# A change to a kernel

A Trainium2 kernel in raw Bass. Each change is traced through the code before it is run; then its result is given, and at the end why.

## The inputs

From the reference program:

~~~python
D_MODEL = 1024
BATCH = 1
SEQ = 256
DEPTH = 2
HEAD_DIM = 64
NSA_HEADS = 8
NSA_KV_HEADS = 2
NSA_GROUP = NSA_HEADS // NSA_KV_HEADS
MOBA_HEADS = 8
MIX_WIDTH = (NSA_HEADS + MOBA_HEADS) * HEAD_DIM
ROT_DIM = HEAD_DIM // 4
ROPE_THETA = 500000.0
CMP_LEN = 32
CMP_STRIDE = 16
CMP_HIDDEN = 256
SLC_BLOCK = 64
SLC_TOPN = 16
WINDOW = 512
MOBA_BLOCK = 256
MOBA_TOPK = 3
Q_BLOCK = 128
SLC_CHUNK = 128
MOBA_CHUNK = 32
D_FF = 2816
EPS = 1e-6
NEG = -1e30
FORCE_BONUS = 1e4
NSA_Q_COLS = NSA_HEADS * HEAD_DIM
NSA_KV_COLS = 3 * 2 * NSA_KV_HEADS * HEAD_DIM
NSA_GATE_COLS = NSA_HEADS * 3
MOBA_COLS = 3 * MOBA_HEADS * HEAD_DIM
IN_COLS = NSA_Q_COLS + NSA_KV_COLS + NSA_GATE_COLS + MOBA_COLS
RW_HEADS = 8
RW_HEAD_DIM = 64
RW_WIDTH = RW_HEADS * RW_HEAD_DIM
RW_DECAY_RANK = 64
RW_ICLR_RANK = 64
RW_GATE_RANK = 128
RW_COLS = 3 * RW_WIDTH + RW_DECAY_RANK + RW_ICLR_RANK + RW_GATE_RANK
RW_GN_EPS = 64e-5
RET_HEADS = 4
RET_QK_DIM = 64
RET_V_DIM = 128
RET_CHUNK = 128
def setup_inputs(seed=0):
    out = dict(first_inputs(seed))
    for name, value in second_inputs(seed + 1).items():
        if name != "x":
            out[name + "_2"] = value
    return out
def setup_inputs(seed=0):
    import zlib
    import numpy as np
    out = dict(_drawn_inputs(seed))
    spreads = {}
    factors = {'norm_ffn1': 3.579,
     'norm_mix': 4.318,
     'pos_ck': 8.0,
     'norm_ffn2': 4.128,
     'rw_w_up_2': 8.0,
     'rw_a0_2': 6.018,
     'rw_k_k_2': 4.867,
     'rw_k_a_2': 4.236,
     'rw_lnx_g_2': 5.402,
     'rw_lnx_b_2': 8.0,
     'sg_ln_g_2': 6.443,
     'sg_ln_b_2': 23.897,
     'ffn_conv_b_2': 4.942,
     'sg_b_2': 3.03}
    for name, (base, spread) in spreads.items():
        noise = np.random.default_rng([zlib.crc32(name.encode()), seed]).standard_normal(out[name].shape)
        drawn = base * np.exp(spread * noise) if base else spread * noise
        out[name] = __import__('jax').numpy.asarray(drawn.astype(out[name].dtype))
    for name, factor in factors.items():
        out[name] = (out[name] * factor).astype(out[name].dtype)
    return out
~~~

## The kernel

This version passes the check below. Parts that the changes do not touch are left out, as marked.

~~~python
from collections import Counter
from contextlib import ExitStack
import concourse.bass as bass
import numpy as np
from concourse import mybir
F32 = mybir.dt.float32
ALU = mybir.AluOpType
ACT = mybir.ActivationFunctionType
AX = mybir.AxisListType.X
P = 128
D = 1024
KT = D // P
S = 256
NT = S // P
DEPTH = 2
D_FF = 2816
# ... lines 17 to 19 left out
NH = 8
# ... lines 21 to 32 left out
FF_W = 2 * P
N_CHUNK = D_FF // FF_W
# ... lines 35 to 37 left out
    half = ROT // 2
# ... lines 39 to 65 left out
def plain(ap):
    return ap.bitcast(F32)
def matmul3(pe, out, lhs, rhs, start, stop):
    pe.matmul(out, lhs[0], rhs[0], start=start, stop=False)
    pe.matmul(out, lhs[0], rhs[1], start=False, stop=False)
    return pe.matmul(out, lhs[1], rhs[0], start=False, stop=stop)
def matmul_halves(pe, out, lhs, rhs, **kind):
    for rows in (slice(0, DH), slice(DH, P)):
        last = pe.matmul(out[rows], lhs[:, rows], rhs, **kind)
    return last
class Chip:
    pass
def load_gain(sp, c, gain, gain_loaded):
    sp.dma_start(c.gain, gain.unsqueeze(0).to_broadcast([P, D])).then_inc(gain_loaded, 16)
# ... lines 80 to 88 stand in the diff
        act.activation(c.h[:, t, cols], c.x[:, t, cols], ACT.Square, accum_out=c.stat[:, n:n + 1]).then_inc(s["sumsq_ready"], 1)
    act.wait_ge(s["sum_ready"], n0["sum_ready"] + t + 1)
    act.activation(c.stat[:, 6 + t:7 + t], c.stat[:, 4 + t:5 + t], ACT.Sqrt, bias=c.eps, scale=1.0 / D
                   ).then_inc(s["root_ready"], 1)
def inverse_root(dve, c, ph, t):
    s, n0 = ph.s, ph.n0
# ... lines 95 to 100 left out
def norm_vector(dve, c, ph, t):
# ... lines 102 to 104 left out
    for half in range(2):
        cols = slice(half * D // 2, (half + 1) * D // 2)
        dve.scalar_tensor_tensor(c.h[:, t, cols], c.x[:, t, cols], c.stat[:, 4 + t:5 + t], c.gain[:, cols],
                                 ALU.mult, ALU.mult).then_inc(ph.s["h_ready"], 1)
def keep_clock(pe, c, n):
# ... lines 110 to 124 stand in the diff
    return {n: stack.enter_context(nc.semaphore(f"{phase}_{n}")) for n in names.split()}
# ... lines 126 to 138 stand in the diff
NORM_COUNTS = dict(sumsq_ready=4, sum_ready=2, root_ready=2, rstd_ready=2, h_ready=4, turned=4, hT_high=4, hT_ready=4)
class Phase:
    prev = nxt = start = final = tables = None
    def __init__(self, nc, phase, names, same_as=None):
        if same_as:
            self.stack, self.s, self.n0 = None, same_as.s, same_as.n0 + same_as.counts
# ... lines 145 to 150 stand in the diff
    nums = [x.num for ph in phases for x in ph.s.values()]
    nc.all_engine_barrier(sems_to_clear=range(min(nums), max(nums) + 1))
    for ph in phases:
        if ph.stack:
            ph.stack.close()
class FfnMemory:
    def __init__(self, at, name, place):
        part = KT * FF_W
        def block(kind, col):
            return at(f"{name}_{kind}_{col}", col, [P, part], F32R if "split" in kind else F32)[:]
        self.hT = at(f"{name}_hT_split", place["hT"], [P, 2, KT, S], F32R)
        self.act = at(f"{name}_act_split", place["act"], [P, 2, 2, 2, S], F32R)
        self.arrived = [[block(f"arrived_gate_up{slot}", col) for col in cols] for slot, cols in enumerate(place["arrived"])]
# ... lines 164 to 168 left out
def blocks(first, *shape):
    width = KT * FF_W
    if not shape:
# ... lines 172 to 181 stand in the diff
    def split(tensor, part, slot):
        return tuple((tensor[slot][lo][part] if part < 2 else tensor[lo][slot]).rearrange(
            "p (k n) -> p k n", k=KT if part < 2 else 2) for lo in range(2))
    w = [[split(mem.parts if part < 2 else mem.down_parts, part, slot) for slot in range(2)] for part in range(3)]
    hT = (hT_parts[:, 0], hT_parts[:, 1])
    act_high, act_low = act_parts[:, 0], act_parts[:, 1]
    acts = c.work[:, 0:4 * S].rearrange("p (s f n) -> p s f n", s=2, f=2)
    if conv is not None:
# ... lines 190 to 200 left out
    def arrived(part, slot):
        return mem.arrived_down if part == 2 else mem.arrived[slot][part]
    def flat(a):
        return a.rearrange("p k n -> p (k n)")
    def sync(sp):
        def load_gu(i, slot, reuse):
            if reuse:
                sp.wait_ge(s["gu_split"], n0["gu_split"] + i * 2 - 2)
# ... lines 209 to 211 left out
        def load_down(i, slot, reuse):
            if reuse:
                sp.wait_ge(s["down_split"], n0["down_split"] + i)
            sp.dma_start(arrived(2, slot), weights[bass.ds(i * (3 * P) + 2 * P, P), :]).then_inc(s["down"], 16)
        def load_taps(i, slot, reuse):
            if conv is not None:
                if reuse:
                    sp.wait_ge(s["act_ready"], n0["act_ready"] + i * 2 - 2)
                sp.dma_start(taps[:, slot], conv[bass.ds(i * P, P), :]).then_inc(taps_loaded[slot], 16)
# ... lines 221 to 245 left out
    def scalar(act):
        def high_part(i, slot, n_loads, reuse, part):
            act.wait_ge(s[gu_loaded[part][slot]], n0[gu_loaded[part][slot]] + n_loads)
            if reuse:
                act.wait_ge(s["hidden_ready"], n0["hidden_ready"] + i * 2 - 2)
            act.activation(flat(w[part][slot][0]), arrived(part, slot), ACT.Copy).then_inc(s["gu_high"], 1)
        def high_gu(i, slot, n_loads, reuse):
            for part in range(2):
                high_part(i, slot, n_loads, reuse, part)
        def high_down(i, slot, reuse):
            act.wait_ge(s["down"], n0["down"] + i * 16 + 16)
# ... lines 257 to 262 stand in the diff
                act.activation(acts[:, slot, f], c.ps[2 * slot + f][:, 0:S], ACT.Silu).then_inc(s["silu_ready"], 1)
        def newest_tap(i, slot, n_loads):
            act.wait_ge(taps_loaded[slot], n_loads)
            for f in range(2):
                act.wait_ge(s["hidden_ready"], n0["hidden_ready"] + i * 2 + f + 1)
# ... lines 268 to 271 left out
        def silu_tapped(i, slot):
            for f in range(2):
                act.wait_ge(s["tapped"], n0["tapped"] + i * 2 + f + 1)
                act.activation(acts[:, slot, f], conv_buf[:, slot, f, 0], ACT.Silu).then_inc(s["silu_ready"], 1)
        def step(i, slot, n_loads, reuse_down):
# ... lines 277 to 280 left out
            else:
# ... lines 282 to 284 left out
                high_gu(i, slot, n_loads, True)
        if ph.prev:
            ph.prev.free_parts(act)
            high_part(0, 0, 16, False, 0)
# ... lines 289 to 302 stand in the diff
            step(i * 2 + LOOP0, 1, i * 16 + 32, True)
            step(i * 2 + LOOP0 + 1, 0, i * 16 + 48, True)
        last_load = 16 * (N_CHUNK // 2)
        if conv is None:
# ... lines 307 to 313 left out
            newest_tap(LAST, 0, last_load + 16)
            silu_tapped(LAST, 0)
    def low_part(dve, i, slot, part):
# ... lines 317 to 325 stand in the diff
            for part in range(2):
                low_part(dve, i, slot, part)
        def low_down(i, slot):
            dve.wait_ge(s["down_high"], n0["down_high"] + i + 1)
            high, low = w[2][slot]
            dve.tensor_tensor(flat(low), arrived(2, slot), plain(flat(high)), ALU.subtract).then_inc(s["down_split"], 1)
        def older_taps(i, slot):
            for f in range(2):
                dve.wait_ge(s["started"], n0["started"] + i * 2 + f + 1)
                for shift in (1, 2):
                    if shift == 2:
                        dve.wait_ge(s["tap_step"], n0["tap_step"] + i * 2 + f + 1)
# ... lines 338 to 341 left out
                    last.then_inc(s["tap_step"] if shift == 1 else s["tapped"], 1)
        def product(i, slot):
            for f in range(2):
                dve.wait_ge(s["silu_ready"], n0["silu_ready"] + i * 2 + f + 1)
                value, out = acts[:, slot, f], act_high[:, slot, f]
                up = c.ps[2 * slot + f][:, S:2 * S] if conv is None else conv_buf[:, slot, f, 1]
                dve.tensor_tensor(value, up, value, ALU.mult).then_inc(s["product_ready"], 1)
                dve.wait_ge(s["product_ready"], n0["product_ready"] + i * 2 + f + 1)
                dve.tensor_copy(out, value).then_inc(s["act_high"], 1)
                dve.wait_ge(s["act_high"], n0["act_high"] + i * 2 + f + 1)
                dve.tensor_tensor(act_low[:, slot, f], value, plain(out), ALU.subtract).then_inc(s["act_ready"], 1)
# ... lines 353 to 362 left out
        def first_gate(f, low_done):
            cols = slice(f * P, (f + 1) * P)
            value = arrived(0, 0).rearrange("p (k n) -> p k n", k=KT)[:, :, cols]
            high, low = (part[:, :, cols] for part in w[0][0])
            dve.tensor_copy(high, value).then_inc(s["first_high"], 1)
# ... lines 368 to 381 stand in the diff
        low_down(0, 0)
        step(2, 0)
        with dve.Fori(0, LOOPS) as i:
            step(i * 2 + LOOP0, 1)
            step(i * 2 + LOOP0 + 1, 0)
        if conv is None:
# ... lines 388 to 395 left out
        if ph.nxt:
            ph.nxt.vector_split(dve)
        for t in range(NT):
            for half in range(2):
                dve.wait_ge(s["bank_done"], n0["bank_done"] + 2 * t + half + 1)
# ... lines 401 to 419 stand in the diff
                    high, low = w[part][slot]
                    for k in range(KT):
                        if first and f == 0 and part == 0 and k in (0, KT // 2):
                            pe.wait_ge(s["hT_ready"], n0["hT_ready"] + (3 if k == 0 else 4))
                        last = matmul3(pe, bank[:, part * S:(part + 1) * S],
                                       (high[:, k, f * P:(f + 1) * P], low[:, k, f * P:(f + 1) * P]),
                                       (hT[0][:, k, :], hT[1][:, k, :]), k == 0, k == KT - 1)
                last.then_inc(s["hidden_ready"], 1)
        def down_bank(slot, f, t, half, start, stop):
            toks, cols = slice(t * P, (t + 1) * P), slice(half * 512, half * 512 + 512)
            return matmul3(pe, acc[t][half][:], (act_high[:, slot, f, toks], act_low[:, slot, f, toks]),
                           tuple(part[:, f, cols] for part in w[2][slot]), start, stop)
        def down(i, slot, first=False):
            pe.wait_ge(s["down_split"], n0["down_split"] + i + 1)
            for f in range(2):
                pe.wait_ge(s["act_ready"], n0["act_ready"] + i * 2 + f + 1)
                for t in range(NT):
# ... lines 437 to 444 stand in the diff
        with pe.Fori(0, LOOPS - 1) as i:
            hidden(i * 2 + LOOP0, 1)
            down(i * 2 + LOOP0 - 1, 0)
            hidden(i * 2 + LOOP0 + 1, 0)
            down(i * 2 + LOOP0, 1)
        hidden(LAST - 1, 1)
        down(LAST - 2, 0)
        hidden(LAST, 0)
        pe.wait_ge(s["down_split"], n0["down_split"] + LAST)
        pe.wait_ge(s["act_ready"], n0["act_ready"] + 2 * LAST)
        for t in range(NT if conv is not None else 1):
# ... lines 456 to 458 left out
        pe.wait_ge(s["down_split"], n0["down_split"] + N_CHUNK)
        pe.wait_ge(s["act_ready"], n0["act_ready"] + 2 * N_CHUNK)
        for half in range(2):
            down_bank(0, 0, 0, half, False, False)
            down_bank(0, 1, 0, half, False, True).then_inc(s["bank_done"], 1)
# ... lines 464 to 469 stand in the diff
        sp.wait_ge(s["h_ready"], n0["h_ready"] + 2 * NT)
    def free_first(sp):
        sp.wait_ge(s["gu_split"], n0["gu_split"] + 2 * N_CHUNK)
    def free_down(sp):
        sp.wait_ge(s["down_split"], n0["down_split"] + N_CHUNK)
    def free_parts(act):
        act.wait_ge(s["hidden_ready"], n0["hidden_ready"] + 2 * N_CHUNK)
    even, odd = 16 * (N_CHUNK - N_CHUNK // 2), 16 * (N_CHUNK // 2)
    ph.counts = Counter(gain_loaded=16, gate0=even, up0=even, gate1=odd, up1=odd, down=16 * N_CHUNK, gu_split=2 * N_CHUNK,
                        down_high=N_CHUNK, down_split=N_CHUNK, down_done=N_CHUNK - 2, bank_done=2 * NT, residual_done=2 * NT,
# ... lines 480 to 490 stand in the diff
class Ring:
    def __init__(self, ph, used, use_counts, arrived, parts):
        self.arrived, self.parts = arrived, parts
        self.s, self.n0, self.used, self.use_counts = ph.s, ph.n0, used, use_counts
    def load(self, sp, n, src):
# ... lines 496 to 498 left out
        sp.dma_start(self.arrived[n % RING][:, 0:width], src).then_inc(self.s[f"unit{n % RING}"], 16)
    def high(self, eng, n, width=UNIT, part=None):
# ... lines 501 to 503 left out
        cols = slice(0, width) if part is None else slice(part * width // 4, (part + 1) * width // 4)
        eng.activation(self.parts[n % RING][0][:, cols], self.arrived[n % RING][:, cols], ACT.Copy
                       ).then_inc(self.s["unit_high"], 4 if part is None else 1)
    def low(self, eng, n, width=UNIT, part=None):
        slot = n % RING
        cols = slice(0, width) if part is None else slice(part * width // 4, (part + 1) * width // 4)
        eng.wait_ge(self.s["unit_high"], self.n0["unit_high"] + 4 * n + (4 if part is None else part + 1))
        last = eng.tensor_tensor(self.parts[slot][1][:, cols], self.arrived[slot][:, cols],
                                 plain(self.parts[slot][0][:, cols]), ALU.subtract)
        if part in (None, 3):
            last.then_inc(self.s["unit_split"], 1)
    def operand(self, n, first, width):
        return tuple(self.parts[n % RING][lo][:, first:first + width] for lo in range(2))
RING_NAMES = " unit0 unit1 unit2 unit_high unit_split"
def both(parts, *index):
    return tuple(parts[(slice(None), lo, *index)] for lo in range(2))
# ... lines 520 to 527 left out
    c.ffn = FfnMemory(at, "ffn", dict(hT=32, act=4128, arrived_down=6176, arrived=(blocks(9200, 2), blocks(23152, 2)),
                                      parts=(blocks(13296, 2, 2), blocks(27248, 2, 2)), down_parts=blocks(35440, 2, 2)))
# ... lines 530 to 578 left out
NSA_COUNTS = dict(gain_loaded=16, unit0=96, unit1=80, unit2=80, pos_loaded=32, wc1_loaded=32, wc2_loaded=64,
# ... lines 580 to 583 left out
                  residual_done=4, projected=23, swapped=14, hid_ready=1, scored=48, kv_ready=1, p_turned=48,
                  cmp_scored=4, added=48, cmp_turned=1, cmp_summed=2, o_turned=4, nsa_out=2, out_ready=4, **NORM_COUNTS)
def nsa_phase(nc, c, gain, w_in, pos, w_c1, w_c2, w_out, same_as=None):
    ph = Phase(nc, "nsa",
                                "gain_loaded pos_loaded wc1_loaded wc2_loaded projected copied swapped sin_done rotated "
                                "kcols_ready pad_ready hid_ready gelu_ready repeated kv_ready kv_copied cmp_scored cmp_masked "
                                "cmp_max_ready cmp_shifted cmp_exp cmp_kept cmp_sum_ready cmp_turned cmp_pT_ready cmp_summed "
                                "scored masked exp_ready p_turned pT_ready added norm_step branch_read nsa_done moba_done o_turned "
                                "oT_high oT_ready nsa_out nsa_added out_ready residual_done" + NORM_NAMES + RING_NAMES, same_as)
    s, n0 = ph.s, ph.n0
# ... lines 594 to 602 left out
    ring = Ring(ph, "projected", [last + 1 for last in last_job] + [N_JOBS + 1], c.units_arrived, c.units_parts)
# ... lines 604 to 617 left out
    low = scratch(NT * 4 * NH)
# ... lines 619 to 632 left out
    def operands(t, b, h):
        if b == 3:
            rows = slice((h % 2) * DH, (h % 2 + 1) * DH)
# ... lines 636 to 670 left out
    def sync(sp):
        prev, before = ph.prev.s, ph.prev.n0
# ... lines 673 to 675 left out
        sp.wait_ge(prev["gu_split"], before["gu_split"] + 2 * N_CHUNK - 2)
        for n in range(N_IN):
            ring.load(sp, n, w_in[:, at:at + width(n)])
            at += width(n)
            if n == RING:
                sp.wait_ge(prev["bank_done"], before["bank_done"] + 2 * NT)
# ... lines 682 to 692 left out
    def gpsimd(pool):
        pool.wait_ge(ph.prev.s["act_ready"], ph.prev.n0["act_ready"] + 2 * N_CHUNK)
        pool.memset(c.hid, 0.0).then_inc(s["pad_ready"], 1)
    def scalar(act):
# ... lines 697 to 712 left out
        def exponent(u):
# ... lines 714 to 718 left out
            act.activation(probs[u % N_PLACES][:, 0:keys], scores[u % 3][:, 0:keys], ACT.Exp, scale=-1.0,
                           bias=low[:, col:col + 1], accum_out=total[:, col:col + 1]).then_inc(s["exp_ready"], 1)
        def copy_probs(u):
# ... lines 722 to 725 left out
            act.activation(probsT[u % N_PLACES][:, 0:keys], turned_place(u), ACT.Copy).then_inc(s["pT_ready"], 1)
        def o_high(n):
            t, ks = o_part(n)
            act.wait_ge(s["o_turned"], n0["o_turned"] + n + 1)
            act.wait_ge(s["projected"], n0["projected"] + N_JOBS)
            act.activation(c.hT_parts[:, 0, ks, t * P:(t + 1) * P], o_bank(n)[:].rearrange("p (k n) -> p k n", k=4),
                           ACT.Copy).then_inc(s["oT_high"], 1)
# ... lines 733 to 764 left out
    def vector(dve):
# ... lines 766 to 786 left out
        def key_columns():
            dve.wait_ge(s["copied"], n0["copied"] + 4)
            dve.wait_ge(s["pos_loaded"], n0["pos_loaded"] + 32)
            for v in range(2):
                for g in range(GROUPS):
                    raw = c.raw[:, CMP_T + 2 * v + g, :].rearrange("p (m j r) -> p r j m", r=2, j=8)
                    for half in range(2):
                        rows = slice(half * DH, (half + 1) * DH)
# ... lines 795 to 816 left out
        def compressed_shift():
# ... lines 818 to 825 left out
            dve.tensor_tensor(flat, flat, c_low.unsqueeze(2).to_broadcast([P, NT * NH, 16]),
                              ALU.subtract).then_inc(s["cmp_shifted"], 1)
# ... lines 828 to 840 left out
        def weights(t, b, n_b):
# ... lines 842 to 875 left out
        def mask(u):
# ... lines 877 to 882 left out
            dve.tensor_tensor_reduce(scores[u % 3][:, 0:keys], score_place(u), c.causal[:, S - keys:S],
                                     -SCALE, 3e38, ALU.add, ALU.min, low[:, col:col + 1]).then_inc(s["masked"], 1)
        def o_low(n):
            t, ks = o_part(n)
# ... lines 887 to 935 left out
        for t in range(NT):
            for half in range(2):
                b = 2 * t + half
                dve.wait_ge(s["out_ready"], n0["out_ready"] + b + 1)
                if b == 0:
# ... lines 941 to 946 stand in the diff
    def tensor(pe):
        if ph.start:
            ph.start.tables_ready(pe)
        turn_tensor(pe, c, FIRST_BANKS, ph)
        pe.wait_ge(s["hT_ready"], n0["hT_ready"] + 3)
# ... lines 952 to 961 left out
        def turned_job(i, ks):
            unit, col, _, _ = jobs[i]
            n_cols = WI_UNITS[unit][1]
            for k in ks:
                if i == 0 and k == KT // 2:
                    pe.wait_ge(s["hT_ready"], n0["hT_ready"] + 4)
# ... lines 968 to 1022 left out
        def compressed_scores(t, g):
# ... lines 1024 to 1026 left out
            rows = slice(g * DH, (g + 1) * DH)
# ... lines 1028 to 1042 left out
        def score_pair(u):
# ... lines 1044 to 1051 left out
            for v in (u, u + 1):
                rows, q, k, _ = operands(*units[v])
# ... lines 1054 to 1079 left out
        def turn_o(n):
            t, ks = o_part(n)
# ... lines 1082 to 1086 left out
        def out_rows(t, k, half):
            pe.wait_ge(s["unit_split"], n0["unit_split"] + N_IN + k // 2 + 1)
            pe.wait_ge(s["oT_ready"], n0["oT_ready"] + k // 4 * NT + t + 1)
            first, final = k == 0 or (t == 0 and k == 4), k == KT - 1 or (t == 0 and k == 3)
# ... lines 1091 to 1103 left out
            elif k == KT - 1:
                last.then_inc(s["out_ready"], 1)
# ... lines 1106 to 1134 left out
        turn_o(3)
        for k in (6, 7):
            for half in range(2):
# ... lines 1138 to 1143 stand in the diff
    def vector_norm(dve, t):
        norm_vector(dve, c, ph, t)
    def free_gain(sp):
        sp.wait_ge(s["h_ready"], n0["h_ready"] + 2 * NT)
# ... lines 1148 to 1156 left out
    ph.counts = Counter(NSA_COUNTS)
    ph.sync, ph.gpsimd, ph.scalar, ph.vector, ph.tensor = sync, gpsimd, scalar, vector, tensor
    ph.vector_split, ph.vector_norm = vector_split, vector_norm
    ph.free_gain, ph.free_first, ph.free_second = free_gain, free_first, free_second
    ph.free_down, ph.free_parts = free_down, free_parts
# ... lines 1162 to 1170 left out
        self.of = {key: self.sb[:, at:at + n] for key, (at, n) in place.items()}
# ... lines 1172 to 1175 left out
class Start:
# ... lines 1177 to 1180 left out
    def sync(self, sp):
        rows = self.x.rearrange("b (t p) d -> p (b t) d", p=P)
        sp.dma_start(self.c.x[:, 0, :], rows[:, 0, :]).then_inc(self.s["x0"], 16)
        self.shared.load(sp)
        sp.dma_start(self.c.x[:, 1, :], rows[:, 1, :]).then_inc(self.s["x1"], 16)
# ... lines 1186 to 1193 left out
def build(nc, a, out):
    with ExitStack() as ctx:
# ... lines 1196 to 1203 left out
        c.gain = c.work[:, D:2 * D]
        c.ps = [ctx.enter_context(nc.psum_tensor(f"bank{i}", [P, 512], F32)) for i in range(8)]
        first = constants()
        shared = Tables(nc, "shared", {k: first.pop(k) for k in SHARED}, a["constants_shared"], SHARED_BASE)
        c.ident, c.eps = shared.of["ident"], shared.of["eps"]
# ... lines 1209 to 1212 left out
        c2.half_sems, c2.x, c2.h, c2.stat, c2.work, c2.gain, c2.ps = c.half_sems, c.x, c.h, c.stat, c.work, c.gain, c.ps
        c2.ident, c2.eps = c.ident, c.eps
# ... lines 1215 to 1223 left out
def first_block(nc, c, c2, a, start, tables2, out):
    def ffn(l, name, same_as=None, **banks):
        return ffn_phase(nc, c, "ffn", c.ffn, a[f"norm_{name}"][l], a[name][l], same_as=same_as, **banks)
    def nsa(l, same_as=None):
        return nsa_phase(nc, c, a["norm_mix"][l], a["w_in"][l], (a["pos_ck"][l], a["pos_cv"][l]),
                         (a["w_ck1"][l], a["w_cv1"][l]), (a["w_ck2"][l], a["w_cv2"][l]), a["w_out"][l], same_as=same_as)
    def follow(before, ph):
        before.nxt, ph.prev = ph, before
    first_map(nc, c)
    ffn1 = ffn(0, "ffn1")
    ffn1.start = start
# ... lines 1235 to 1241 stand in the diff
    ffn3 = ffn(1, "ffn1", ffn2)
# ... lines 1243 to 1249 stand in the diff
    second_map(nc, c2)
    halves = [HalfUnits(c2, c2.half_sems, l) for l in range(DEPTH)]
    def rw_project(l):
# ... lines 1253 to 1303 left out
def final_norm_phase(nc, c, name, gain, out):
    ph = Phase(nc, name, "gain_loaded scaled stored" + NORM_NAMES)
    s = ph.s
    rows = c.work[:, 0:D]
    def sync(sp):
        sp.wait_ge(ph.prev.s["act_ready"], ph.prev.n0["act_ready"] + 2 * N_CHUNK)
        sp.dma_start(rows, gain.unsqueeze(0).to_broadcast([P, D])).then_inc(s["gain_loaded"], 16)
# ... lines 1311 to 1322 left out
        for half in range(2):
# ... lines 1324 to 1332 left out
    ph.sync, ph.scalar, ph.vector_split, ph.vector_norm = sync, scalar, vector_split, vector_norm
    return ph
def middle_norm(nc, c, gain):
    ph = Phase(nc, "norm_final", "gain_loaded residual_done" + NORM_NAMES)
    s = ph.s
    rows = c.work[:, 0:D]
    def load(sp):
        sp.dma_start(rows, gain.unsqueeze(0).to_broadcast([P, D])).then_inc(s["gain_loaded"], 16)
    def vector_norm(dve, t):
# ... lines 1342 to 1344 left out
        for half in range(2):
            cols = slice(half * D // 2, (half + 1) * D // 2)
            dve.scalar_tensor_tensor(c.x[:, t, cols], c.x[:, t, cols], c.stat[:, 4 + t:5 + t], rows[:, cols],
                                     ALU.mult, ALU.mult).then_inc(s["residual_done"], 1)
    ph.load, ph.vector_norm = load, vector_norm
# ... lines 1350 to 1353 left out
PAIRS = 4
# ... lines 1355 to 1367 left out
def second_constants():
    c = {}
    half = DH // 2
# ... lines 1371 to 1381 left out
    for h in range(RET_H):
        first = np.where(i >= j, gamma[h] ** np.maximum(i - j, 0), 0)
        c[f"ret_decay{h}"] = np.concatenate([first, first[:, :P]], 1).astype(np.float32)
    s, t = np.arange(P)[:, None], np.arange(P)[None, :]
    before, until = (s < t).astype(np.float32), (s <= t).astype(np.float32)
# ... lines 1387 to 1391 left out
    for level in range(1, LEVELS - 1):
        b = 2**level
        low = (s // (2 * b) == t // (2 * b)) & (s % (2 * b) >= b) & (t % (2 * b) < b)
# ... lines 1395 to 1436 left out
    c.low = at("level_rows", 39632, [P, 2, 512])
# ... lines 1438 to 1442 left out
    c.merged_parts = at("merged_parts", LOCAL, [P, 2, KT, S], F32R)
# ... lines 1444 to 1447 left out
class HalfUnits:
    NAMES = "half0 half1 half2 half_high half_split used"
    def __init__(self, c, s, layer):
        self.arrived, self.parts, self.s, self.layer = c.half_arrived, c.half_parts, s, layer
# ... lines 1452 to 1454 left out
    def split_of(self, n):
        return self.layer * N_HALF_UNITS + n + 1
    def used_of(self, n):
        return self.layer * (N_HALF_UNITS - RING) + n + 1
    def load(self, sp, n, src):
        if n >= RING:
            sp.wait_ge(self.s["half_split"], self.split_of(n - RING))
        sp.dma_start(self.arrived[n % RING], src).then_inc(self.s[f"half{n % RING}"], 16)
    def high(self, act, n):
# ... lines 1464 to 1466 left out
        act.activation(self.parts[n % RING][:, 0], self.arrived[n % RING], ACT.Copy).then_inc(self.s["half_high"], 1)
    def low(self, dve, n):
        dve.wait_ge(self.s["half_high"], self.split_of(n))
        high, low = both(self.parts[n % RING])
        dve.tensor_tensor(low, self.arrived[n % RING], plain(high), ALU.subtract).then_inc(self.s["half_split"], 1)
    def operand(self, n, first, width):
        return tuple(self.parts[n % RING][:, lo, first:first + width] for lo in range(2))
def rw_project_phase(nc, c, gain, w_in, vecs, w_up, a_up, g_up, halves, mix_w, arrived, parts, half_after):
    ph = Phase(nc, "rw_project", "gain_loaded vecs_loaded low_loaded "
                               "projected copied keep_ready mixed "
                               "thin_ready small_ready z_ready act_step kk_ready heads_summed norm_ready "
                               "swapped rotated v_turned v_copied rk_ready bonus_ready g_ready "
                               "dve_step centred exps_ready" + NORM_NAMES + RING_NAMES)
# ... lines 1480 to 1486 left out
    ring = Ring(ph, "projected", [last + 1 for last in last_job], arrived, parts)
# ... lines 1488 to 1501 left out
    def sync(sp):
        prev, before = ph.prev.s, ph.prev.n0
# ... lines 1504 to 1688 left out
    def tensor(pe):
        turn_tensor(pe, c, FIRST_BANKS, ph)
        pe.wait_ge(s["hT_ready"], 3)
        def project(lo, hi, after=None):
# ... lines 1693 to 1725 left out
        for j in range(PAIRS):
            for half, first_bank in ((0, 4), (1, 6)):
                rows = slice(half * DH, (half + 1) * DH)
# ... lines 1729 to 1770 left out
    ph.sync, ph.scalar, ph.vector, ph.tensor = sync, scalar, vector, tensor
    ph.vector_split, ph.vector_norm = vector_split, vector_norm
# ... lines 1773 to 1777 left out
FIRST_OUT = FIRST_BR0 + KT // 2
N_HALF_UNITS = FIRST_OUT + KT
# ... lines 1780 to 1791 left out
def scan_mix_phase(nc, c, lnx_g, lnx_b, sg_ln_g, sg_ln_b, sg_w, sg_b, ring, mix_w):
    ph = Phase(nc, "scan_mix", "lnx_loaded ln_loaded ws_loaded zeroed eye_ready sg_summed sg_mean "
                              "sg_squared sg_rooted sg_ready sg_done ret_scored decayed ret_used ret_squared "
                              "ret_summed ret_rooted ret_normed ret_done ws_turned ws_copied y_turned y_high y_copied "
                              "scored kept scored_t kept_t crossed cross_copied low_ready inner_ready inner_copied outer_ready updated x_turned x_copied "
                              "rhs_ready rhs_copied b_turned b_copied joined join_copied w_ready w_copied state_ready state_copied y_ready "
                              "factors_step gn_step centred squared summed rooted y_done rw_turned rw_high "
# ... lines 1799 to 1801 left out
    half_split, used = ring.s["half_split"], ring.s["used"]
# ... lines 1803 to 1811 left out
    low, inner = c.low[:], c.inner[:]
# ... lines 1813 to 1824 left out
    rows = a_rows.rearrange("p u n -> p (u n)")
# ... lines 1826 to 1828 left out
    factor = c.gt[:]
# ... lines 1830 to 1868 left out
    def scalar(act):
# ... lines 1870 to 1954 left out
        def turned_high(t):
            act.wait_ge(s["rw_turned"], t + 1)
            act.activation(c.y_rw_parts[:, 0, :, t * P:(t + 1) * P], bank4(2 + t), ACT.Copy).then_inc(s["rw_high"], 1)
# ... lines 1958 to 1993 left out
    def vector(dve):
# ... lines 1995 to 2033 left out
        def branch_low(i):
            t = i % NT
            dve.wait_ge(s["y_high"], i + 1)
            high, low_part = both(c.y_parts, i // NT, slice(None), slice(t * P, (t + 1) * P))
            dve.tensor_tensor(low_part, branch_bank(i), plain(high), ALU.subtract).then_inc(s["y_copied"], 1)
# ... lines 2039 to 2136 left out
        def centre(ch):
# ... lines 2138 to 2142 left out
            dve.tensor_tensor(heads(row), heads(row), wide(means), ALU.subtract).then_inc(s["centred"], 1)
# ... lines 2144 to 2154 left out
        def turned_low(t):
            dve.wait_ge(s["rw_high"], t + 1)
            high, low_part = both(c.y_rw_parts, slice(None), slice(t * P, (t + 1) * P))
            dve.tensor_tensor(low_part, bank4(2 + t), plain(high), ALU.subtract).then_inc(s["rw_copied"], 1)
# ... lines 2159 to 2183 left out
        for p in range(KT // 2):
# ... lines 2185 to 2194 left out
            dve.tensor_tensor(c.merged_parts[:, 1, two], merged[:, two], plain(c.merged_parts[:, 0, two]),
                              ALU.subtract).then_inc(s["merged_low"], 1)
        for m in range(FIRST_OUT, N_HALF_UNITS):
            after(m)
        for t in range(NT):
            for part in range(2):
                b = 2 * t + part
# ... lines 2202 to 2207 stand in the diff
    def tensor(pe):
        def gate(m):
            _, f, b = PIECES[m]
            pe.wait_ge(half_split, ring.split_of(m))
# ... lines 2212 to 2226 left out
        def branches(m):
            _, f, _ = PIECES[m]
            pe.wait_ge(half_split, ring.split_of(m))
# ... lines 2230 to 2237 left out
        def branch0(m):
            _, p, _ = PIECES[m]
            pe.wait_ge(half_split, ring.split_of(m))
# ... lines 2241 to 2244 left out
            for i in range(2):
                for k in range(4):
                    last = matmul3(pe, c.ps[p % 2][:, i * S:(i + 1) * S], ring.operand(m, (i * 4 + k) * P, P),
                                   both(c.y_rw_parts, k), k == 0, k == 3)
            last.then_inc(used, 1)
        def out_rows(m):
            _, k, _ = PIECES[m]
# ... lines 2252 to 2266 stand in the diff
            if kind == "gate":
                gate(m)
            elif kind == "branch" and b == 1:
                branches(m)
            elif kind == "branch":
# ... lines 2272 to 2306 left out
        def score(ch, j):
            n, toks = ch * PAIRS + j, slice(ch * P, (ch + 1) * P)
# ... lines 2309 to 2507 left out
        def turn_y(t):
            pe.wait_ge(s["y_done"], t + 1)
            for j in range(PAIRS):
                last = pe.transpose(c.ps[2 + t][:, j * P:(j + 1) * P], y[:, t, j * P:(j + 1) * P], c.ident)
# ... lines 2512 to 2515 left out
        turn_y(1)
        piece(TAIL + 9)
        for m in range(FIRST_BR0, N_HALF_UNITS - RING):
# ... lines 2519 to 2528 stand in the diff
        sp.wait_ge(s["merged_low"], KT // 2)
    def free_parts(act):
        act.wait_ge(s["merged_low"], KT // 2)
    ph.sync, ph.gpsimd, ph.scalar, ph.vector, ph.tensor = sync, gpsimd, scalar, vector, tensor
    ph.free_gain, ph.free_first, ph.free_second, ph.free_down, ph.free_parts = free_gain, free_first, free_first, free_first, free_parts
# ... lines 2534 to 2540 left out
        last = l + 1 == DEPTH
        project = final_norm_phase(nc, c, "final", a["final_g_2"], out) if last else rw_project(l + 1)
        scan_mix.nxt, conv_ffn.prev = conv_ffn, scan_mix
        conv_ffn.nxt, project.prev = project, conv_ffn
# ... lines 2545 to 2578 left out
def laid_out(a):
# ... lines 2580 to 2604 left out
    conv = np.concatenate([a.pop("ffn_conv_w_2"), a.pop("ffn_conv_b_2")[:, None]], 1)
# ... lines 2606 to 2616 left out
    for name, value in laid_out(inputs).items():
# ... lines 2618 to 2623 left out
~~~

## The check

Each version is built for the chip and then run in the instruction-level simulator with its race detector on. The run must end, and the outputs must be finite and agree with the reference within bounds. A version can fail by a data race, a semaphore race, a deadlock, NaN or inf, wrong values, a read of memory that it has not written, or a refusal by the build. The simulator fills memory that was never written with NaN and refuses most reads of bytes that still belong to an earlier tile.

## Change 1, to the kernel above

~~~diff
--- before.py
+++ after.py
@@ -80,9 +80,11 @@
 NORM_NAMES = " sumsq_ready sum_ready root_ready rstd_ready h_ready turned hT_high hT_ready"
 def root_table(act, c):
     act.activation(c.stat[:, 7:8], c.eps, ACT.Sqrt)
-def norm_scalar(act, c, ph, t, before=None):
+def norm_scalar(act, c, ph, t, before=None, between=None):
     s, n0 = ph.s, ph.n0
     for half in range(2):
+        if half and between:
+            between()
         n, cols = 2 * t + half, slice(half * D // 2, (half + 1) * D // 2)
         if before:
             before.x_ready(act, t, half)
@@ -110,15 +112,20 @@
     for _ in range(n):
         pe.matmul(c.ps[4][:, 0:P], c.ident, c.ident, start=True, stop=True)
 FIRST_BANKS = (0, 1, 2, 3)
+def turn_block(pe, c, banks, ph, b):
+    t, k0 = b // 2, (b % 2) * 4
+    pe.wait_ge(ph.s["h_ready"], ph.n0["h_ready"] + b + 1)
+    for k in range(k0, k0 + 4):
+        last = pe.transpose(c.ps[banks[b]][:, (k - k0) * P:(k - k0 + 1) * P], c.h[:, t, k * P:(k + 1) * P], c.ident)
+    last.then_inc(ph.s["turned"], 1)
+def turn_tile(pe, c, banks, ph, t):
+    for b in (2 * t, 2 * t + 1):
+        turn_block(pe, c, banks, ph, b)
 def turn_tensor(pe, c, banks, ph):
     for b in range(2 * NT):
-        t, k0 = b // 2, (b % 2) * 4
-        if ph.prev and t:
+        if ph.prev and b >= 2:
             keep_clock(pe, c, 2 if b % 2 else 9)
-        pe.wait_ge(ph.s["h_ready"], ph.n0["h_ready"] + b + 1)
-        for k in range(k0, k0 + 4):
-            last = pe.transpose(c.ps[banks[b]][:, (k - k0) * P:(k - k0 + 1) * P], c.h[:, t, k * P:(k + 1) * P], c.ident)
-        last.then_inc(ph.s["turned"], 1)
+        turn_block(pe, c, banks, ph, b)
     if ph.prev:
         keep_clock(pe, c, 4)
 def phase_semaphores(nc, stack, phase, names):
@@ -126,13 +133,14 @@
 def turned_block(c, banks, parts_of, b):
     t, k = b // 2, (b % 2) * 4
     return c.ps[banks[b]][:].rearrange("p (k n) -> p k n", k=4), parts_of[:, k:k + 4, t * P:(t + 1) * P]
-def turned_high_scalar(act, c, banks, ph, high):
-    for b in range(2 * NT):
+BLOCKS = range(2 * NT)
+def turned_high_scalar(act, c, banks, ph, high, of=BLOCKS):
+    for b in of:
         act.wait_ge(ph.s["turned"], ph.n0["turned"] + b + 1)
         bank, out = turned_block(c, banks, high, b)
         act.activation(out, bank, ACT.Copy).then_inc(ph.s["hT_high"], 1)
-def turned_low_vector(dve, c, banks, ph, high, low):
-    for b in range(2 * NT):
+def turned_low_vector(dve, c, banks, ph, high, low, of=BLOCKS):
+    for b in of:
         dve.wait_ge(ph.s["hT_high"], ph.n0["hT_high"] + b + 1)
         bank, out = turned_block(c, banks, low, b)
         dve.tensor_tensor(out, bank, plain(turned_block(c, banks, high, b)[1]), ALU.subtract).then_inc(ph.s["hT_ready"], 1)
@@ -145,6 +153,10 @@
         else:
             self.stack, self.n0 = ExitStack(), Counter()
             self.s = phase_semaphores(nc, self.stack, phase, names)
+    def turn_early(self, pe):
+        pass
+    def vector_between(self, dve):
+        pass
     def x_ready(self, eng, t, half):
         eng.wait_ge(self.s["residual_done"], self.n0["residual_done"] + 2 * t + half + 1)
 def end_phases(nc, *phases):
@@ -172,10 +184,10 @@
         return first
     step = width * int(np.prod(shape[1:]))
     return [blocks(first + n * step, *shape[1:]) for n in range(shape[0])]
-def ffn_phase(nc, c, phase, mem, gain, weights, factor=0.5, conv=None, turn_banks=FIRST_BANKS, same_as=None):
+def ffn_phase(nc, c, phase, mem, gain, weights, factor=0.5, conv=None, turn_banks=FIRST_BANKS, row_banks=(4, 5), same_as=None):
     ph = Phase(nc, phase, "gain_loaded gate0 gate1 up0 up1 down first_high first_low gu_high gu_split "
                           "down_high down_split hidden_ready silu_ready product_ready act_high act_ready down_done "
-                          "bank_done residual_done" + NORM_NAMES + (" taps0 taps1 started tap_step tapped" if conv is not None else ""), same_as)
+                          "bank_done residual_done up_split rows_ready rows_copied" + NORM_NAMES + (" taps0 taps1 started tap_step tapped" if conv is not None else ""), same_as)
     s, n0 = ph.s, ph.n0
     gu_loaded = (("gate0", "gate1"), ("up0", "up1"))
     hT_parts, act_parts = mem.hT, mem.act
@@ -257,6 +269,11 @@
             if reuse:
                 act.wait_ge(s["down_done"], n0["down_done"] + i - 1)
             act.activation(flat(w[2][slot][0]), arrived(2, slot), ACT.Copy).then_inc(s["down_high"], 1)
+        def copy_rows(t):
+            act.wait_ge(s["rows_ready"], n0["rows_ready"] + t + 1)
+            act.activation(c.h[:, t, 0:2 * S], c.ps[row_banks[t]][:], ACT.Copy).then_inc(s["rows_copied"], 1)
+        def turned_high(of=BLOCKS):
+            turned_high_scalar(act, c, turn_banks, ph, hT[0], of)
         def silu(i, slot):
             for f in range(2):
                 act.wait_ge(s["hidden_ready"], n0["hidden_ready"] + i * 2 + f + 1)
@@ -289,14 +306,21 @@
         if ph.start:
             ph.start.shared_ready(act)
         root_table(act, c)
-        for t in range(NT):
-            norm_scalar(act, c, ph, t, ph.prev or ph.start)
-            if ph.prev and t == 0:
-                high_part(0, 0, 16, False, 1)
-        turned_high_scalar(act, c, turn_banks, ph, hT[0])
-        if not ph.prev:
+        if ph.prev:
+            norm_scalar(act, c, ph, 0, ph.prev)
             high_part(0, 0, 16, False, 1)
-        high_gu(1, 1, 16, False)
+            norm_scalar(act, c, ph, 1, ph.prev, lambda: turned_high((0, 1)))
+            turned_high((2, 3))
+            high_part(1, 1, 16, False, 0)
+            copy_rows(0)
+            high_part(1, 1, 16, False, 1)
+            copy_rows(1)
+        else:
+            for t in range(NT):
+                norm_scalar(act, c, ph, t, ph.start)
+            turned_high()
+            high_part(0, 0, 16, False, 1)
+            high_gu(1, 1, 16, False)
         high_down(0, 0, False)
         step(2, 0, 32, False)
         with act.Fori(0, LOOPS) as i:
@@ -317,9 +341,23 @@
         dve.wait_ge(s["gu_high"], n0["gu_high"] + (i * 2 + part + (1 if ph.prev else 0)))
         high, low = w[part][slot]
         dve.tensor_tensor(flat(low), arrived(part, slot), plain(flat(high)), ALU.subtract).then_inc(s["gu_split"], 1)
+    def low_up(dve, q):
+        dve.wait_ge(s["gu_high"], n0["gu_high"] + 2)
+        ks = slice(2 * q, 2 * q + 2)
+        high, low = w[1][0]
+        value = arrived(1, 0).rearrange("p (k n) -> p k n", k=KT)[:, ks]
+        dve.tensor_tensor(low[:, ks], value, plain(high[:, ks]), ALU.subtract).then_inc(s["gu_split" if q == 3 else "up_split"], 1)
+    def turned_low(dve, of):
+        turned_low_vector(dve, c, turn_banks, ph, hT[0], hT[1], of)
     def vector_split(dve):
         low_part(dve, 0, 0, 0)
+    def vector_between(dve):
+        low_up(dve, 0)
+        turned_low(dve, (0, 1))
     def vector_norm(dve, t):
+        if t:
+            low_up(dve, 1)
+            low_up(dve, 2)
         norm_vector(dve, c, ph, t)
     def vector(dve):
         def low_gu(i, slot):
@@ -368,14 +406,14 @@
             dve.wait_ge(s["first_high"], n0["first_high"] + f + 1)
             dve.tensor_tensor(low, value, plain(high), ALU.subtract).then_inc(low_done, 1)
         if ph.prev:
-            turned_low_vector(dve, c, turn_banks, ph, hT[0], hT[1])
-            low_part(dve, 0, 0, 1)
+            low_up(dve, 3)
+            turned_low(dve, (2, 3))
         else:
             for t in range(NT):
                 norm_vector(dve, c, ph, t)
             dve.wait_ge(s["gate0"], n0["gate0"] + 16)
             first_gate(0, s["first_low"])
-            turned_low_vector(dve, c, turn_banks, ph, hT[0], hT[1])
+            turned_low(dve, BLOCKS)
             low_part(dve, 0, 0, 1)
             first_gate(1, s["gu_split"])
         low_gu(1, 1)
@@ -401,19 +439,56 @@
                 cols = slice(half * 512, half * 512 + 512)
                 dve.scalar_tensor_tensor(c.x[:, t, cols], acc[t][half][:], factor, c.x[:, t, cols],
                                          ALU.mult, ALU.add).then_inc(s["residual_done"], 1)
+                if ph.nxt and t and half == 0:
+                    ph.nxt.vector_between(dve)
             if ph.nxt:
                 ph.nxt.vector_norm(dve, t)
+    def turn_early(pe):
+        turn_tile(pe, c, turn_banks, ph, 0)
     def tensor(pe):
+        def rows(t, part, ks):
+            toks = slice(t * P, (t + 1) * P)
+            high, low = w[part][0]
+            for k in ks:
+                if part == 0 and k % 4 == 0:
+                    pe.wait_ge(s["hT_ready"], n0["hT_ready"] + 2 * t + k // 4 + 1)
+                last = matmul3(pe, c.ps[row_banks[t]][:, part * S:(part + 1) * S], (hT[0][:, k, toks], hT[1][:, k, toks]),
+                               (high[:, k, :], low[:, k, :]), k == 0, k == KT - 1)
+            if part and ks.stop == KT:
+                last.then_inc(s["rows_ready"], 1)
+        def turn_rows(t):
+            pe.wait_ge(s["rows_copied"], n0["rows_copied"] + t + 1)
+            for f in range(2):
+                for part in range(2):
+                    last = pe.transpose(c.ps[f][:, part * S + t * P:part * S + (t + 1) * P],
+                                        c.h[:, t, part * S + f * P:part * S + (f + 1) * P], c.ident)
+                if t:
+                    last.then_inc(s["hidden_ready"], 1)
+        def hidden_by_rows():
+            pe.wait_ge(s["gu_split"], n0["gu_split"] + 1)
+            rows(0, 0, range(KT))
+            for q in range(3):
+                pe.wait_ge(s["up_split"], n0["up_split"] + q + 1)
+                rows(0, 1, range(2 * q, 2 * q + 2))
+            turn_tile(pe, c, turn_banks, ph, 1)
+            pe.wait_ge(s["gu_split"], n0["gu_split"] + 2)
+            rows(0, 1, range(6, KT))
+            rows(1, 0, range(KT))
+            turn_rows(0)
+            rows(1, 1, range(KT))
         if ph.start:
             ph.start.shared_ready(pe)
-        turn_tensor(pe, c, turn_banks, ph)
-        def hidden(i, slot, first=False):
+        if not ph.prev:
+            turn_tensor(pe, c, turn_banks, ph)
+        def hidden(i, slot, first=False, after_first=None):
             for f in range(2):
                 bank = c.ps[2 * slot + f]
                 for part in range(2):
-                    if first and not ph.prev and f == 0:
+                    if after_first and f == 0 and part == 1:
+                        after_first()
+                    if first and f == 0:
                         pe.wait_ge(s["gu_split" if part else "first_low"], n0["gu_split" if part else "first_low"] + 1)
-                    elif first and not ph.prev:
+                    elif first:
                         pe.wait_ge(s["gu_split"], n0["gu_split"] + 2)
                     else:
                         pe.wait_ge(s["gu_split"], n0["gu_split"] + i * 2 + part + 1)
@@ -437,8 +512,12 @@
                     for half in range(2):
                         last = down_bank(slot, f, t, half, first and f == 0, False)
             last.then_inc(s["down_done"], 1)
-        hidden(0, 0, first=True)
-        hidden(1, 1)
+        if ph.prev:
+            hidden_by_rows()
+            hidden(1, 1, after_first=lambda: turn_rows(1))
+        else:
+            hidden(0, 0, first=True)
+            hidden(1, 1)
         down(0, 0, first=True)
         hidden(2, 0)
         down(1, 1)
@@ -464,6 +543,8 @@
         for half in range(2):
             for f in range(2 if conv is None else 0):
                 down_bank(1, f, 1, half, False, False)
+            if half and ph.nxt:
+                ph.nxt.turn_early(pe)
             down_bank(0, 0, 1, half, False, False)
             down_bank(0, 1, 1, half, False, True).then_inc(s["bank_done"], 1)
     def free_gain(sp):
@@ -480,11 +561,12 @@
                         **{name: 2 * N_CHUNK for name in "hidden_ready silu_ready product_ready act_high act_ready".split()},
                         **NORM_COUNTS)
     def count_first():
-        ph.counts.update(dict(gu_high=2 * N_CHUNK) if ph.prev else dict(gu_high=2 * N_CHUNK - 1, first_high=2, first_low=1))
+        ph.counts.update(dict(gu_high=2 * N_CHUNK, up_split=3, rows_ready=2, rows_copied=2) if ph.prev else dict(gu_high=2 * N_CHUNK - 1, first_high=2, first_low=1))
     ph.count_first = count_first
     ph.free_gain, ph.free_first, ph.free_second, ph.free_down, ph.free_parts = free_gain, free_first, free_first, free_down, free_parts
     ph.sync, ph.scalar, ph.vector, ph.tensor = sync, scalar, vector, tensor
     ph.vector_split, ph.vector_norm = vector_split, vector_norm
+    ph.turn_early, ph.vector_between = turn_early, vector_between
     return ph
 RING = 3
 UNIT = KT * 2 * P
@@ -941,6 +1023,8 @@
                     dve.wait_ge(s["nsa_added"], n0["nsa_added"] + 2)
                 cols = slice(half * 512, half * 512 + 512)
                 dve.tensor_tensor(c.x[:, t, cols], out_bank(t, 4, half)[:], c.x[:, t, cols], ALU.add).then_inc(s["residual_done"], 1)
+                if t and half == 0:
+                    ph.nxt.vector_between(dve)
             if t == 0:
                 ph.nxt.vector_split(dve)
             ph.nxt.vector_norm(dve, t)
@@ -1138,6 +1222,8 @@
                 out_rows(0, k, half)
         for half in range(2):
             for k in range(4, KT):
+                if half and k == 6:
+                    ph.nxt.turn_early(pe)
                 out_rows(1, k, half)
     def vector_split(dve):
         ring.low(dve, 0, width(0))
@@ -1235,7 +1321,7 @@
     ffn1.count_first()
     nsa1 = nsa(0)
     nsa1.start = start
-    ffn2 = ffn(0, "ffn2", ffn1, turn_banks=(3, 7, 5, 6))
+    ffn2 = ffn(0, "ffn2", ffn1, turn_banks=(3, 7, 5, 6), row_banks=(4, 7))
     follow(ffn1, nsa1)
     follow(nsa1, ffn2)
     ffn2.count_first()
@@ -1243,7 +1329,7 @@
     follow(ffn2, ffn3)
     ffn3.count_first()
     nsa2 = nsa(1, nsa1)
-    ffn4 = ffn(1, "ffn2", ffn3, turn_banks=(3, 7, 5, 6))
+    ffn4 = ffn(1, "ffn2", ffn3, turn_banks=(3, 7, 5, 6), row_banks=(4, 7))
     follow(ffn3, nsa2)
     follow(nsa2, ffn4)
     ffn4.count_first()
@@ -2202,6 +2288,8 @@
                 dve.wait_ge(s["out_ready"], b + 1)
                 cols = slice(part * 512, part * 512 + 512)
                 dve.tensor_tensor(c.x[:, t, cols], c.ps[4 + b][:], c.x[:, t, cols], ALU.add).then_inc(s["residual_done"], 1)
+                if t and part == 0:
+                    ph.nxt.vector_between(dve)
             if t == 0:
                 ph.nxt.vector_split(dve)
             ph.nxt.vector_norm(dve, t)
@@ -2252,15 +2340,15 @@
             pe.wait_ge(half_split, ring.split_of(m))
             pe.wait_ge(s["merged_low"], k // 2 + 1)
             for t in range(NT):
-                last = out_tile(m, t)
+                for part in range(2):
+                    last = out_tile(m, t, part)
             last.then_inc(used, 1)
-        def out_tile(m, t):
+        def out_tile(m, t, part):
             _, k, _ = PIECES[m]
-            for part in range(2):
-                last = matmul3(pe, c.ps[4 + 2 * t + part][:], both(c.merged_parts, k, slice(t * P, (t + 1) * P)),
-                               ring.operand(m, part * 512, 512), k == 0, k == KT - 1)
-                if k == KT - 1:
-                    last.then_inc(s["out_ready"], 1)
+            last = matmul3(pe, c.ps[4 + 2 * t + part][:], both(c.merged_parts, k, slice(t * P, (t + 1) * P)),
+                           ring.operand(m, part * 512, 512), k == 0, k == KT - 1)
+            if k == KT - 1:
+                last.then_inc(s["out_ready"], 1)
             return last
         def piece(m):
             kind, _, b = PIECES[m]
@@ -2519,10 +2607,13 @@
             piece(m)
         pe.wait_ge(s["merged_low"], KT // 2)
         for t in range(NT):
-            for m in range(N_HALF_UNITS - RING, N_HALF_UNITS):
-                if t == 0:
-                    pe.wait_ge(half_split, ring.split_of(m))
-                out_tile(m, t)
+            for part in range(2):
+                for m in range(N_HALF_UNITS - RING, N_HALF_UNITS):
+                    if t == 0 and part == 0:
+                        pe.wait_ge(half_split, ring.split_of(m))
+                    if t and part and m == N_HALF_UNITS - 1:
+                        ph.nxt.turn_early(pe)
+                    out_tile(m, t, part)
     def free_gain(sp):
         sp.wait_ge(s["merged_step"], KT)
     def free_first(sp):
~~~

### Trace

1. Hunks in order.
- `norm_scalar` gains `between`, run between the two Square halves.
- `turn_tensor` is split into `turn_block` and `turn_tile`. Its keep_clock condition becomes `b >= 2`.
- `turned_high_scalar` and `turned_low_vector` take a block list.
- `Phase` gets empty `turn_early` and `vector_between`.
- `ffn_phase` gets `row_banks` and semaphores up_split, rows_ready, rows_copied.
- ACT gets `copy_rows` (row bank to c.h[:, t, 0:512]) and a new order.
- DVE gets `low_up` in quarters and early blocks 0 and 1.
- PE gets `rows`, `turn_rows`, `hidden_by_rows`, and `turn_early` in the predecessor's tail.
- Counts are updated. ffn2 and ffn4 use row banks (4, 7).
- The nsa and scan_mix tails call the hooks. `out_tile` takes a part.

2. `turn_tensor` for nsa and ffn1: b runs 0..3, and t nonzero is the same as b >= 2. The `9` or `2` keep_clock counts are unchanged. No change there.

3. Values of the row path. `rows(t, part, ks)` has hT[:, k, toks] (128 tokens) stationary and high[:, k, :] (256 columns) moving. The output is [tokens, 256] at columns part*256 of one bank. `copy_rows` moves all 512 columns. `turn_rows` transposes c.h[:, t, part*256+f*128 ...] into ps[f] columns part*256+t*128. The old `hidden` put [features, tokens] at part*256 in ps[f] for slot 0, so both tiles together fill the same 512 columns. The values match, and the operand shapes are the kinds already used (512 columns in one bank).

4. Can the two groups in one row bank clear each other? Gate starts at k == 0 and ends at k == 7 before up starts with k == 0. By the Trainium skill's PSUM page, first_mm clears bits over the bank, not data, so the finished gate columns survive. Up is cut into ks 0-1, 2-3, 4-5, then 6-7 after `turn_tile(1)`. Only k == 0 carries start, and the transposes go to other banks: (2, 3) or (5, 6) against row bank 4. Closed.

5. Semaphore values for a phase with prev. gu_high: gate is 1, up is 2, chunk 1 gives 3 and 4. gu_split: `vector_split` gives 1, and `low_up(3)` gives 2 through `"gu_split" if q == 3`. up_split gets 3. `low_gu(1, 1)` waits for gu_high 1*2+part+1, that is 3 and 4, which both `high_part(1, 1, ...)` supply. rows_ready rises only for part 1 with ks.stop == 8, so 2 in all. rows_copied is 2. hidden_ready rises twice, in `turn_rows(1)` (f = 0, 1). `count_first` adds exactly 3, 2, 2 for prev phases and none for ffn1. ffn3 and ffn4 are built after their model's count_first, so n0 agrees.

6. Deadlock question at the tail. ffn2 PE: t = 0 banks, then t = 1 half 0 gives bank_done 3. At half 1, `turn_early` waits for h_ready 1 and 2. DVE: residual 0 and 1, `vector_split` before the loop (gu_high 1 comes first on ACT), then norm 0 gives h_ready 1 and 2. ACT has finished norm_scalar(0), which needs residual_done 1 and 2 only. PE proceeds. DVE takes bank_done 3, gives residual_done 3, then `low_up(0)` (gu_high 2, issued by ACT after norm 0) and `turned_low((0, 1))` (hT_high 1, 2). ACT does Square (1,0) on residual_done 3, then turned_high on turned 1 and 2, which PE has given. DVE then waits for bank_done 4, produced after `turn_early` without waiting on DVE again. The chain closes.

7. The nsa tail: `for half`, then k = 4..7. out_ready 3 falls at half 0, k = 7, before `turn_early` at half 1, k = 6. scan_mix: order is now part, then m; out_ready 3 comes at part 0 and `turn_early` before the last m of part 1. Each half_split wait sits at t = 0, part 0, before any use. Both have the step 6 shape.

8. Start of the next phase. PE: gu_split 1, hT_ready 1 and 2, up_split 1..3 (low_up 0 in between, 1 and 2 in vector_norm(1) before norm_vector), `turn_tile(1)` on h_ready 3, 4, then gu_split 2 from `low_up(3)`, which needs only gu_high 2. rows(1, 0) waits hT_ready 3, 4. ACT turned_high(2, 3), gate of chunk 1, `copy_rows(0)` on rows_ready 1, which is already issued ahead of turn_rows(0). Then up of chunk 1 and `copy_rows(1)` on rows_ready 2, needed by turn_rows(1) inside hidden(1, 1). Part 0 of hidden(1, 1) needs gu_split 3, from gu_high 3. No cycle.

9. PSUM reuse, ffn2 to ffn3, banks 0 and 1: chunk 10 has slot 0, so it used banks 0 and 1. PE waited for `act_ready` 2*N_CHUNK before the last down, and the product is behind that. Early turning is safe. turn_rows(0) rewrites 0 and 1 after hT_ready 2. hidden(1, 1) writes 2 and 3 after hT_ready 4. Row banks 4, 5: accumulator banks of the previous tile 0 only if `acc` is laid out that way; its line is left out. Bank 5 is written only after hT_ready 3, hence after all residuals. Bank 4 was already written by keep_clock before h_ready 3 in the passing order, behind tile 0's reads alone. down(0, 0) overwrites row banks after `rows_copied` 2. Closed.

10. PSUM, nsa to ffn2, banks 3 and 7: `out_bank` is left out. Could tile 1's last bank be 3 or 7? Formerly blocks 0 and 1 were turned behind h_ready 1 and 2, which DVE gives before it reads tile 1's banks, so a tile 1 bank would already have been overwritten unread. They are therefore not tile 1's. Row bank 7 follows turned block 1, whose DVE read precedes hT_ready 3. Banks 0 and 1 are written by turn_rows(0) after tile 1's residual. Closed.

11. c.h: copy_rows(0) overwrites tile 0 after rows_ready 1, behind turn_early's transposes in PE order. MATMULs complete in program order by the Trainium skill's TensorE page. copy_rows(1) is behind turn_tile(1). turn_rows(1) reads before hidden_ready 2. In the conv phase conv_buf's place is left out, so any overlap with c.h cannot be settled.

12. SBUF written earlier than before: ACT now writes hT[:, :, tokens 0:128] while PE still has out_rows(1, 6..7, 1) to run. nsa keeps oT in `c.hT_parts[:, 0, ks, t * P:(t + 1) * P]`, and tile 1 reads tokens 128:256. If both names share one base, as the same [P, 2, KT, S] form allows, the two are disjoint. The nsa base line is left out. The same holds for merged_parts, of which tile 1's columns are read last. For ffn2 to ffn3 the last read of hT is hidden(10), before act_ready.

13. `low_up(0)` writes w[1][0] low, columns 19440 to 21488, before the predecessor's last out rows. ffn to ffn: the parts are free at hidden_ready 2*N_CHUNK, through free_parts. nsa and scan_mix: ring places and their free_parts for nsa are left out. scan_mix waits for merged_low 4, which does not cover the half ring. The gate low block next to it, 17392 to 19440, was already written this early. The printed lines show no overlap.

14. Reuse of weights: chunk 2's high parts wait for hidden_ready 2, after every `rows` read of w[.][0]. Arrived slots are reloaded on gu_split 2, behind all four DVE quarters in its strict FIFO. final_norm and middle_norm inherit the empty hooks from `Phase`.

15. Forecast: nothing printed fails. Counts, wait chain, banks and layout agree. The riskiest new access is the early write of hT and up-low beside the predecessor's last matmuls. Its hT side closes on the token split `t * P:(t + 1) * P`, given a shared base; the remaining doubt is a race through left-out placement lines. A pass is expected.

Verdict before the run: it passes the check (chance of passing: 77 in 100).

### Result

The version passed the check. It also gave the right result on a Trainium2 chip.

## Why change 1 passed

A near version failed with a data race:

~~~text
PsumBankConflict: PSUM bank conflict (core 0): Activation READ(bank4) and the earlier PE WRITE(bank4) both use PSUM bank 4, partitions 0-31, and nothing orders them: the earlier instruction is PE instruction #2535 and engine Activation is only synchronized with PE instructions through #2517.
Prior Instruction I-6651 :  PE Matmult out=[dt.float32@bank4_set+256:[[512, 128], [1, 256]]] in=[dt.float32r@ffn_split_gate_up0_15344_60_set+1280:[[2048, 128], [1, 256]], dt.float32r@ffn_hT_split_52_set+3328:[[4096, 128], [1, 128]]] start_tensor_calc=False stop_tensor_calc=False tile_size=(128, 128) tile_position=(0, 0) 
[cut]
~~~

From that version to this one (the hunks that bear on the fault; one other is left out):

~~~diff
--- before.py
+++ after.py
@@ -270,8 +270,7 @@
                 act.wait_ge(s["down_done"], n0["down_done"] + i - 1)
             act.activation(flat(w[2][slot][0]), arrived(2, slot), ACT.Copy).then_inc(s["down_high"], 1)
-        def copy_rows(t, part):
-            cols = slice(part * S, (part + 1) * S)
-            act.wait_ge(s["rows_ready"], n0["rows_ready"] + 2 * t + part + 1)
-            act.activation(c.h[:, t, cols], c.ps[row_banks[t]][:, cols], ACT.Copy).then_inc(s["rows_copied"], 1)
+        def copy_rows(t):
+            act.wait_ge(s["rows_ready"], n0["rows_ready"] + t + 1)
+            act.activation(c.h[:, t, 0:2 * S], c.ps[row_banks[t]][:], ACT.Copy).then_inc(s["rows_copied"], 1)
         def turned_high(of=BLOCKS):
             turned_high_scalar(act, c, turn_banks, ph, hT[0], of)
@@ -312,11 +311,9 @@
             high_part(0, 0, 16, False, 1)
             norm_scalar(act, c, ph, 1, ph.prev, lambda: turned_high((0, 1)))
-            copy_rows(0, 0)
             turned_high((2, 3))
             high_part(1, 1, 16, False, 0)
-            copy_rows(0, 1)
+            copy_rows(0)
             high_part(1, 1, 16, False, 1)
-            copy_rows(1, 0)
-            copy_rows(1, 1)
+            copy_rows(1)
         else:
             for t in range(NT):
@@ -458,8 +455,8 @@
                 last = matmul3(pe, c.ps[row_banks[t]][:, part * S:(part + 1) * S], (hT[0][:, k, toks], hT[1][:, k, toks]),
                                (high[:, k, :], low[:, k, :]), k == 0, k == KT - 1)
-            if ks.stop == KT:
+            if part and ks.stop == KT:
                 last.then_inc(s["rows_ready"], 1)
         def turn_rows(t):
-            pe.wait_ge(s["rows_copied"], n0["rows_copied"] + 2 * t + 2)
+            pe.wait_ge(s["rows_copied"], n0["rows_copied"] + t + 1)
             for f in range(2):
                 for part in range(2):
~~~

The riskiest place is the row bank that gate and up share: PE writes gate to columns 0:256 and up to columns 256:512, and ACT copies it out. `if part and ks.stop == KT:` raises `rows_ready` only after the last up matmul, so `copy_rows` reads a bank whose PE writes are complete. PE next overwrites it in `down(0, 0, first=True)`, behind `act_ready`, which depends on the `hidden_ready` of `turn_rows(1)` and so on `rows_copied` 2.

The near version had `if ks.stop == KT:`, so gate alone released `copy_rows(0, 0)`, issued before `turned_high((2, 3))`. The columns were disjoint but the bank was not. In the message the PE write is at `bank4_set+256`, with weights at +1280 = 5*256 and hT at +3328 = 2048 + 5*256: the up half of tile 0, k = 5, third matmul of `matmul3`. The Activation read is likely `copy_rows(0, 0)`. The gap from #2517 to #2535 is 18 = 6*3, which fits synchronization through gate's last matmul if waits are not counted.

The deciding rule is that two engines need an order per PSUM bank and 32-partition quadrant, whatever the columns. The message and the Trainium skill's PSUM page agree.

The trace in hindsight. The forecast was right. Steps 5 and 9 carry the close: "rows_ready rises only for part 1 with ks.stop == 8, so 2 in all", and `down(0, 0)` after `rows_copied` 2. One detail of step 13 is false: it gives `low_up(0)` columns 19440 to 21488, which is the whole up-low block, while `ks = slice(2 * q, 2 * q + 2)` with q = 0 covers only 2*256 = 512 columns, 19440 to 19952. The stated range contains the true one, so the step's conclusion does not change.

The reason is only partly reached. Step 4 examines the shared bank for PE accumulation bits alone, and no step asks whether ACT could read gate while PE writes up. Step 15 ranks the early hT and up-low writes as the riskiest instead.

Steps 9, 10, 11, 12 and 13 lean on left-out placements (`acc`, `out_bank`, `conv_buf`, the nsa hT base, the ring places). The pass under the race detector and the right chip result settle those doubts for this build.

To carry over. When a change lets ACT evacuate a PSUM bank that PE fills in two column halves, check that the releasing semaphore follows the last PE write to the whole bank, or that PE waits for the copy before it writes the other half, since disjoint columns do not separate the engines.
